# A change to a kernel

A Trainium2 kernel in Tile. Each change is traced through the code before it is run; then its result is given, and at the end why.

## The inputs

From the reference program:

~~~python
D_MODEL = 1024
BATCH = 1
SEQ = 1024
DEPTH = 1
PLE_DIM = 256
CONV_HEADS = 8
CONV_HEAD_DIM = 64
CONV_WIDTH = CONV_HEADS * CONV_HEAD_DIM
CONV_K = 3
MLA_HEADS = 8
Q_LORA = 256
KV_LORA = 128
QK_NOPE = 64
QK_ROPE = 32
V_HEAD = 64
MLA_WIDTH = MLA_HEADS * V_HEAD
D_MIX = CONV_WIDTH + MLA_WIDTH
D_IN = 3 * CONV_WIDTH + Q_LORA + KV_LORA + QK_ROPE
D_FF = 2816
FFN_CONV_K = 3
Q_BLOCK = 128
ROPE_THETA = 10000.0
EPS = 1e-6
kernel_name = "hybrid_shortconv_mla_convffn_ple"
_first_inputs = setup_inputs
_narrow_inputs = setup_inputs
~~~

The reference program's inputs, by name, type and shape:

~~~text
x: float32 [1, 1024, 1024]
p: float32 [1, 1, 1024, 256]
norm_mix_g: float32 [1, 1024]
w_in: float32 [1, 1024, 1952]
conv_w: float32 [1, 3, 512]
q_norm_g: float32 [1, 256]
w_uq: float32 [1, 256, 768]
kv_norm_g: float32 [1, 128]
w_ukv: float32 [1, 128, 1024]
w_o: float32 [1, 1024, 1024]
norm_ffn_g: float32 [1, 1024]
w_up: float32 [1, 1024, 5632]
ffn_conv_w: float32 [1, 3, 5632]
ffn_conv_b: float32 [1, 5632]
w_down: float32 [1, 2816, 1024]
ple_norm_g: float32 [1, 1024]
w_ple_gate: float32 [1, 1024, 1024]
w_ple_proj: float32 [1, 256, 1024]
final_norm_g: float32 [1024]
~~~

## The kernel

This version passes the check below. Lines that stand in the diff are not repeated here, as marked.

~~~python
from contextlib import ExitStack
import concourse.bass as bass
import concourse.tile as tile
from concourse import mybir
from concourse._compat import with_exitstack
F32 = mybir.dt.float32
FR = mybir.dt.float32r
AF = mybir.ActivationFunctionType
ALU = mybir.AluOpType
AX = mybir.AxisListType
P = 128
S = 1024
D = 1024
H = 8
NC_ = D // P
# ... lines 16 to 95 stand in the diff
        tt(out=s, in0=s, in1=v, op=ALU.mult)
        ts(out=s, in0=s, scalar1=-0.5, scalar2=1.5, op0=ALU.mult, op1=ALU.add)
# ... lines 98 to 116 stand in the diff
            act(out=t, in_=src, func=AF.Copy, scale=vc(w + 1))
        else:
            act(out=t, in_=src, func=AF.Identity, scale=vc(w + 1), bias=vc(bias))
# ... lines 120 to 247 stand in the diff
        mm(p, kvh[:, c], vwl, start=False, stop=False)
        mm(p, kvl[:, c], vwh, start=False, stop=True)
# ... lines 250 to 446 stand in the diff
    pos = np.arange(S, dtype=np.float32)
    inv = (np.float32(10000.0) ** (-np.arange(0, dim, 2, dtype=np.float32) / np.float32(dim))).astype(np.float32)
    ang = pos[None, :] * inv[:, None]
    cos, sin = np.cos(ang), np.sin(ang)
    c = np.zeros((P, S + P), np.float32)
    c[0:64, 0:S] = 1.0
    c[64:80, 0:S] = cos
    c[80:96, 0:S] = cos
    c[96:112, 0:S] = -sin
    c[112:128, 0:S] = sin
    c[:, S:] = np.eye(P, dtype=np.float32)
    return c
def kernel(**inputs):
    import numpy as np
    import concourse.bacc as bacc
    from concourse.bass_utils import run_bass_kernel_spmd
    a = {k: np.asarray(v) for k, v in inputs.items()}
    cat = np.concatenate
    def chunks(w):
        return w.reshape(-1, P, w.shape[1])
    def unit(w):
        return np.ascontiguousarray(chunks(w).transpose(1, 0, 2)).reshape(P, -1)
    def units_dk(w, per):
        k, n = w.shape[0] // P, w.shape[1] // P
        t = w.reshape(k, P, n // per, per, P).transpose(2, 1, 3, 0, 4)
        return [t[i].reshape(P, -1) for i in range(n // per)]
    w_in, w_o, w_up, w_dn = a["w_in"][0], a["w_o"][0], a["w_up"][0], a["w_down"][0]
    us = []
    for b in range(4):
        for o in (0, 1024, 512):
            us.append(unit(w_in[:, o + b * P:o + b * P + P]))
    us += units_dk(w_o[0:512], 2)
    us += units_dk(w_o[512:1024], 2)
# ... lines 480 to 488 stand in the diff
    us += units_dk(a["w_ple_proj"][0], 4)
    def swap(w):
        return cat([w[..., 16:32], w[..., 0:16]], -1)
    kr = w_in[:, 1920:1952]
    wlat = cat([w_in[:, 1536:1952], swap(kr)], 1).reshape(NC_, P, 448)
    uq = a["w_uq"][0].reshape(2, P, H, 96)
    uq = cat([uq, swap(uq[..., 64:96])], -1)
    uq = uq.reshape(2, P, 4, 256).transpose(2, 1, 0, 3).reshape(4, P, 512)
    ukv = a["w_ukv"][0].reshape(P, H, 2, 64).transpose(0, 2, 1, 3).reshape(P, 1024)
    def col(v):
        return v.reshape(-1, P).T
    def convw(w):
        n = w.shape[1] // P
        return w.reshape(3, n, P).transpose(2, 1, 0)
    fw = convw(a["ffn_conv_w"][0]).reshape(P, 2, NFF, 3).transpose(0, 2, 1, 3).reshape(P, -1)
    fb = col(a["ffn_conv_b"][0]).reshape(P, 2, NFF).transpose(0, 2, 1).reshape(P, -1)
    vecs = cat([col(a["norm_mix_g"][0]), col(a["norm_ffn_g"][0]), col(a["ple_norm_g"][0]),
                col(a["final_norm_g"]), col(a["q_norm_g"][0]), col(a["kv_norm_g"][0]),
                convw(a["conv_w"][0]).reshape(P, -1), fw, fb], 1)
    arrs = {
        "xT": a["x"][0].T.reshape(NC_, P, S),
# ... lines 510 to 515 stand in the diff
        "cst": _constants(),
    }
    nc = bacc.Bacc("TRN2", target_bir_lowering=False, num_devices=1, dynamic_dma_scratch_size=1024)
    arrays, args = {}, []
    for k, v in arrs.items():
        v = np.ascontiguousarray(v)
        assert v.dtype == np.float32
# ... lines 523 to 529 stand in the diff
    return np.ascontiguousarray(o.reshape(D, S).T).reshape(1, S, D)
~~~

## The check

Each version is built for the chip and then run in the instruction-level simulator with its race detector on. The run must end, and the outputs must be finite and agree with the reference within bounds. A version can fail by a data race, a semaphore race, a deadlock, NaN or inf, wrong values, a read of memory that it has not written, or a refusal by the build. The simulator fills memory that was never written with NaN and refuses most reads of bytes that still belong to an earlier tile. Tile gives a tile its slot at its first write; tiles of one tag take their slots in the order in which the code first writes them, while other ready work may be reordered; a deadlock over slots is found when the kernel is built.

## Change 1, to the kernel above

~~~diff
--- before.py
+++ after.py
@@ -16,80 +16,110 @@
 NFF = 22
 EPS = 1e-6
 SCALE = 96.0 ** -0.5
-GROUPS = [4, 4, 4, 4, 4, 2]
+GROUPS = [4, 4, 4, 4, 3, 3]
 V_MIX, V_FFN, V_PLE, V_FIN, V_Q, V_KV, V_CW, V_FW, V_FB = 0, 8, 16, 24, 32, 34, 35, 47, 179
 NV = 223
-U_CONV, U_OC, U_OM, U_UP, U_DN, U_GATE, U_PROJ, NU = 0, 12, 16, 20, 64, 86, 94, 96
+U_CONV, U_OC, U_OM, U_UP, U_GATE, U_PROJ = 0, 12, 16, 20, 64, 72
 @with_exitstack
-def tile_block(ctx, tc, xT, pT, wlat, wun, wuq, wukv, vecs, cst, out):
+def tile_block(ctx, tc, xT, pT, wlat, wun, wdn, wuq, wukv, vecs, cst, out):
     nc = tc.nc
     mm = nc.tensor.matmul
     act = nc.scalar.activation
     tt = nc.vector.tensor_tensor
+    ptt = nc.gpsimd.tensor_tensor
     stt = nc.vector.scalar_tensor_tensor
-    const = ctx.enter_context(tc.tile_pool(name="const", bufs=1, side="left"))
-    wp = ctx.enter_context(tc.tile_pool(name="wp", bufs=2, side="left"))
-    tmp = ctx.enter_context(tc.tile_pool(name="tmp", bufs=6, side="left"))
-    ps = ctx.enter_context(tc.tile_pool(name="ps", bufs=3, space=bass.MemoryType.PSUM))
-    dram = ctx.enter_context(tc.tile_pool(name="dram", bufs=1, space=bass.MemoryType.DRAM))
+    ctx.enter_context(tc.manual_schedule(engines={mybir.EngineType.PE}))
     def pool(name, side, bufs=1):
         st = ExitStack()
         p = st.enter_context(tc.tile_pool(name=name, bufs=bufs, side=side, reuse_waits="tile"))
         return p, st.close
-    def ft(nm="t"):
-        return tmp.tile([P, S], F32, name="tmp")
+    const, const_done = pool("const", "left")
+    wp, wp_done = pool("wp", "left", 2)
+    tmp, tmp_done = pool("tmp", "left", 4)
+    ps = ctx.enter_context(tc.tile_pool(name="ps", bufs=2, space=bass.MemoryType.PSUM))
+    dram = ctx.enter_context(tc.tile_pool(name="dram", bufs=1, space=bass.MemoryType.DRAM))
+    f = lambda t: t.bitcast(F32)
+    HALF = [slice(0, 512), slice(512, 1024)]
+    tpool = [tmp]
+    def ft(dt=F32, shape=None):
+        return tpool[0].tile(shape or [P, S], dt, name="tmp")
     def big():
         return ps.tile([P, S], F32, name="big")
     def small():
-        return ps.tile([P, 512], F32, name="small", bufs=2)
-    f = lambda t: t.bitcast(F32)
+        return ps.tile([P, 512], F32, name="small", bufs=4)
+    def halves(p):
+        return [p[:, s] for s in HALF]
+    def pieces(acc):
+        if isinstance(acc, list):
+            return [(acc[i], HALF[i]) for i in range(2)]
+        return [(acc, slice(0, S))]
+    clock = [0.0]
+    later = []
+    def defer(us, fn):
+        later.append((clock[0] + us, len(later), fn))
+    def tick(us):
+        clock[0] += us
+        while True:
+            due = [x for x in later if x[0] <= clock[0]]
+            if not due:
+                return
+            x = min(due)
+            later.remove(x)
+            x[2]()
+    def flush():
+        while later:
+            x = min(later)
+            later.remove(x)
+            x[2]()
     vec = const.tile([P, NV], F32, name="vec")
     nc.scalar.dma_start(out=vec, in_=vecs)
     ident = const.tile([P, P], F32, name="ident")
-    nc.scalar.dma_start(out=ident, in_=cst[:, S:S + P])
     ones = const.tile([P, 1], F32, name="ones")
     nc.vector.memset(ones, 1.0)
     onesr = const.tile([P, P], FR, name="onesr")
     nc.vector.memset(f(onesr), 1.0)
     def vc(i):
         return vec[:, i:i + 1]
+    def load_raw(src, n=1024, eng=None):
+        raw = wp.tile([P, n], F32, name="wraw", bufs=3)
+        (eng or nc.sync).dma_start(out=raw, in_=src)
+        return raw
     def load_unit(src, n=1024):
-        raw = wp.tile([P, n], F32, name="wraw", bufs=3)
-        nc.sync.dma_start(out=raw, in_=src)
+        raw = load_raw(src, n)
         wh = wp.tile([P, n], FR, name="whi")
         wl = wp.tile([P, n], FR, name="wlo")
         act(out=wh, in_=raw, func=AF.Copy)
-        nc.gpsimd.tensor_tensor(out=wl, in0=raw, in1=f(wh), op=ALU.subtract)
+        ptt(out=wl, in0=raw, in1=f(wh), op=ALU.subtract)
         return wh, wl
-    def gemm(p, wh, wl, xh, xl, first, last):
-        for h in range(2):
-            s = slice(h * 512, h * 512 + 512)
-            mm(p[:, s], wh, xh[:, s], start=first, stop=False)
-        for h in range(2):
-            s = slice(h * 512, h * 512 + 512)
-            mm(p[:, s], wh, xl[:, s], start=False, stop=False)
-        for h in range(2):
-            s = slice(h * 512, h * 512 + 512)
-            mm(p[:, s], wl, xh[:, s], start=False, stop=last)
-    def unit_gemm(u, xh, xl):
-        wh, wl = load_unit(wun[u])
-        p = big()
-        n = len(xh)
-        for k in range(n):
-            c = slice(k * P, k * P + P)
-            gemm(p, wh[:, c], wl[:, c], xh[k], xl[k], k == 0, k == n - 1)
-        return p
-    def rbc(ss, dim, name):
+    def gemm(acc, wh, wl, xh, xl, first, last, sl=HALF):
+        hv = acc if isinstance(acc, list) else halves(acc)
+        for p, s in zip(hv, sl):
+            mm(p, wh, xh[:, s], start=first, stop=False)
+        for p, s in zip(hv, sl):
+            mm(p, wh, xl[:, s], start=False, stop=False)
+        for p, s in zip(hv, sl):
+            mm(p, wl, xh[:, s], start=False, stop=last)
+        tick(0.648 * len(sl))
+    def blocks(acc, w, base, xh, xl, ks, n):
+        for k in ks:
+            c = slice((base + k) * P, (base + k) * P + P)
+            gemm(acc, w[0][:, c], w[1][:, c], xh[k], xl[k], k == 0, k == n - 1)
+    def unit_gemm(u, xh, xl, acc=None):
+        w = load_unit(wun[u])
+        acc = acc or big()
+        blocks(acc, w, 0, xh, xl, range(8), 8)
+        return acc
+    def rbc_a(ss, dim, n=8):
         p8 = small()
-        for t in range(8):
+        for t in range(n):
             mm(p8[:, t:t + 1], ss[:, t * P:t * P + P], ones, start=True, stop=True)
-        v = const.tile([P, 8], F32, name="rv", bufs=2)
-        s = const.tile([P, 8], F32, name="rs", bufs=2)
-        y = const.tile([P, 8], F32, name="ry", bufs=2)
-        yh = const.tile([P, 8], FR, name="ryh", bufs=2)
-        yl = const.tile([P, 8], F32, name="ryl", bufs=2)
+        v = const.tile([P, 8], F32, name="rv", bufs=2)[:, 0:n]
+        s = const.tile([P, 8], F32, name="rs", bufs=2)[:, 0:n]
+        y = const.tile([P, 8], F32, name="ry", bufs=2)[:, 0:n]
+        yh = const.tile([P, 8], FR, name="ryh", bufs=2)[:, 0:n]
+        yl = const.tile([P, 8], F32, name="ryl", bufs=2)[:, 0:n]
         ts = nc.vector.tensor_scalar
-        ts(out=v, in0=p8[:, 0:8], scalar1=1.0 / dim, scalar2=EPS, op0=ALU.mult, op1=ALU.add)
+        ts(out=v, in0=p8[:, 0:n], scalar1=1.0 / dim, scalar2=EPS, op0=ALU.mult, op1=ALU.add)
         act(out=s, in_=v, func=AF.Sqrt)
         nc.vector.reciprocal(out=y, in_=s)
         tt(out=s, in0=y, in1=y, op=ALU.mult)
@@ -98,19 +128,28 @@
         tt(out=y, in0=y, in1=s, op=ALU.mult)
         nc.vector.tensor_copy(out=yh, in_=y)
         tt(out=yl, in0=y, in1=f(yh), op=ALU.subtract)
-        dh = tmp.tile([P, 8, P], FR, name="tmp")
-        dl = tmp.tile([P, 8, P], FR, name="tmp")
-        idb = ident.unsqueeze(1).to_broadcast([P, 8, P])
-        tt(out=dh, in0=idb, in1=f(yh).unsqueeze(2).to_broadcast([P, 8, P]), op=ALU.mult)
-        nc.gpsimd.tensor_tensor(out=dl, in0=idb, in1=yl.unsqueeze(2).to_broadcast([P, 8, P]), op=ALU.mult)
-        pb = big()
-        for h in range(2):
-            mm(pb[:, h * 512:h * 512 + 512], onesr, dh[:, h * 4:h * 4 + 4, :], start=True, stop=False)
-        for h in range(2):
-            mm(pb[:, h * 512:h * 512 + 512], onesr, dl[:, h * 4:h * 4 + 4, :], start=False, stop=True)
-        r = const.tile([P, S], F32, name="rbc", bufs=2)
-        nc.scalar.copy(out=r, in_=pb)
+        dh = ft(FR, [P, 8, P])[:, 0:n]
+        dl = ft(FR, [P, 8, P])[:, 0:n]
+        idb = ident.unsqueeze(1).to_broadcast([P, n, P])
+        tt(out=dh, in0=idb, in1=f(yh).unsqueeze(2).to_broadcast([P, n, P]), op=ALU.mult)
+        tt(out=dl, in0=idb, in1=yl.unsqueeze(2).to_broadcast([P, n, P]), op=ALU.mult)
+        return dh, dl
+    def rbc_b(dh, dl, pl, n=8):
+        r = pl.tile([P, S], F32, name="rbc")[:, 0:n * P] if pl else None
+        for h in range(n // 4):
+            p = small()
+            c = slice(h * 4, h * 4 + 4)
+            mm(p, onesr, dh[:, c, :], start=True, stop=False)
+            mm(p, onesr, dl[:, c, :], start=False, stop=True)
+            if pl is None:
+                return p
+            nc.scalar.copy(out=r[:, HALF[h]], in_=p)
         return r
+    def rbc(ss, dim, pl, wait_a, wait_b, then, n=8):
+        def a():
+            dh, dl = rbc_a(ss, dim, n)
+            defer(wait_b, lambda: then(rbc_b(dh, dl, pl, n)))
+        defer(wait_a, a)
     def conv3(src, w, bias):
         t = ft()
         if bias is None:
@@ -120,128 +159,144 @@
         stt(out=t[:, 1:S], in0=src[:, 0:S - 1], scalar=vc(w), in1=t[:, 1:S], op0=ALU.mult, op1=ALU.add)
         stt(out=t[:, 0:S - 1], in0=src[:, 1:S], scalar=vc(w + 2), in1=t[:, 0:S - 1], op0=ALU.mult, op1=ALU.add)
         return t
-    def split(src, hi, lo):
+    def split(src, hi, lo, eng=None):
         nc.scalar.copy(out=hi, in_=src)
-        nc.gpsimd.tensor_tensor(out=lo, in0=src, in1=f(hi), op=ALU.subtract)
+        (eng or nc.gpsimd).tensor_tensor(out=lo, in0=src, in1=f(hi), op=ALU.subtract)
     def split_gain(x, g, hi, lo):
         act(out=hi, in_=x, func=AF.Copy, scale=g)
         stt(out=lo, in0=x, scalar=g, in1=f(hi), op0=ALU.mult, op1=ALU.subtract)
-    def square_acc(ss, x, first):
+    def square_acc(ss, x, first, eng=None):
         if first:
             act(out=ss, in_=x, func=AF.Square)
         else:
-            q = ft()
+            q = ft()[:, 0:x.shape[1]]
             act(out=q, in_=x, func=AF.Square)
-            nc.gpsimd.tensor_tensor(out=ss, in0=ss, in1=q, op=ALU.add)
+            (eng or nc.gpsimd).tensor_tensor(out=ss, in0=ss, in1=q, op=ALU.add)
+    def times(out_, acc, b):
+        for p, s in pieces(acc):
+            tt(out=out_[:, s], in0=p, in1=b[:, s], op=ALU.mult)
     latp, lat_done = pool("latp", "left")
-    ycp, yc_done = pool("ycp", "right")
     hp, h_done = pool("hp", "right")
     rawp, raw_done = pool("rawp", "right")
+    qh = [latp.tile([P, S], FR, name=f"qh{i}") for i in range(2)]
+    ql = [latp.tile([P, S], FR, name=f"ql{i}") for i in range(2)]
+    kvh = latp.tile([P, S], FR, name="kvh")
+    kvl = latp.tile([P, S], FR, name="kvl")
     T = latp.tile([P, S], F32, name="ropet")
-    nc.scalar.dma_start(out=T, in_=cst[:, 0:S])
+    kth = [latp.tile([P, S], FR, name=f"kth{i}") for i in range(3)]
+    ktl = [latp.tile([P, S], FR, name=f"ktl{i}") for i in range(3)]
     hh = [hp.tile([P, S], FR, name=f"hh{c}") for c in range(NC_)]
     hl = [hp.tile([P, S], FR, name=f"hl{c}") for c in range(NC_)]
     ss = rawp.tile([P, S], F32, name="ss")
     pq = [big(), big()]
-    pkv = big()
+    pkv = [small(), small()]
     pkr = [small(), small()]
     for c in range(NC_):
         x = ft()
         nc.sync.dma_start(out=x, in_=xT[c])
-        raw = wp.tile([P, 448], F32, name="wraw", bufs=3)
-        nc.scalar.dma_start(out=raw, in_=wlat[c])
+        raw = load_raw(wlat[c], 448, nc.scalar if c == 0 else nc.sync)
+        if c == 1:
+            nc.sync.dma_start(out=ident, in_=cst[:, S:S + P])
         wh = wp.tile([P, 512], FR, name="whi")
         wl = wp.tile([P, 384], FR, name="wlo")
         nc.vector.tensor_copy(out=wh[:, 0:384], in_=raw[:, 0:384])
         nc.vector.tensor_copy(out=wh[:, 448:512], in_=raw[:, 384:448])
+        split_gain(x, vc(V_MIX + c), hh[c], hl[c])
         tt(out=wl, in0=raw[:, 0:384], in1=f(wh)[:, 0:384], op=ALU.subtract)
         tt(out=wh[:, 384:448], in0=raw[:, 384:448], in1=f(wh)[:, 448:512], op=ALU.subtract)
-        split_gain(x, vc(V_MIX + c), hh[c], hl[c])
         square_acc(ss, x, c == 0)
         a, z = c == 0, c == NC_ - 1
         gemm(pq[0], wh[:, 0:128], wl[:, 0:128], hh[c], hl[c], a, z)
         gemm(pq[1], wh[:, 128:256], wl[:, 128:256], hh[c], hl[c], a, z)
         gemm(pkv, wh[:, 256:384], wl[:, 256:384], hh[c], hl[c], a, z)
         for h in range(2):
-            mm(pkr[h], wh[:, 384:512], hh[c][:, h * 512:h * 512 + 512], start=a, stop=False)
+            mm(pkr[h], wh[:, 384:512], hh[c][:, HALF[h]], start=a, stop=False)
         for h in range(2):
-            mm(pkr[h], wh[:, 384:512], hl[c][:, h * 512:h * 512 + 512], start=False, stop=z)
+            mm(pkr[h], wh[:, 384:512], hl[c][:, HALF[h]], start=False, stop=z)
+        tick(0.87)
+    nc.sync.dma_start(out=T, in_=cst[:, 0:S])
     rawq = [rawp.tile([P, S], F32, name=f"rawq{i}") for i in range(2)]
     rawkv = rawp.tile([P, S], F32, name="rawkv")
     rawkr = rawp.tile([P, S], F32, name="rawkr")
-    for i in range(2):
-        nc.scalar.copy(out=rawq[i], in_=pq[i])
-    nc.vector.tensor_copy(out=rawkv, in_=pkv)
+    nc.vector.tensor_copy(out=rawq[0], in_=pq[0])
+    nc.scalar.copy(out=rawq[1], in_=pq[1])
     krt = ft()
     for h in range(2):
-        s = slice(h * 512, h * 512 + 512)
+        s = HALF[h]
+        nc.scalar.copy(out=rawkv[:, s], in_=pkv[h])
         nc.scalar.copy(out=krt[64:128, s], in_=pkr[h][0:64])
         tt(out=rawkr[64:128, s], in0=pkr[h][64:128], in1=krt[64:128, s], op=ALU.add)
-    r1 = rbc(ss, D, "mix")
-    qh = [latp.tile([P, S], FR, name=f"qh{i}") for i in range(2)]
-    ql = [latp.tile([P, S], FR, name=f"ql{i}") for i in range(2)]
-    kvh = latp.tile([P, S], FR, name="kvh")
-    kvl = latp.tile([P, S], FR, name="kvl")
-    kth = [latp.tile([P, S], FR, name=f"kth{i}") for i in range(2)]
-    ktl = [latp.tile([P, S], FR, name=f"ktl{i}") for i in range(2)]
-    def lat_scale():
-        for t in rawq + [rawkv]:
-            nc.gpsimd.tensor_tensor(out=t, in0=t, in1=r1, op=ALU.mult)
-        tt(out=rawkr[64:128], in0=rawkr[64:128], in1=r1[64:128], op=ALU.mult)
+    def lat_norm(rows, dim, g, his, los):
+        ssx = ft()
+        for i, t in enumerate(rows):
+            square_acc(ssx, t, i == 0)
+        def then(r):
+            for i, t in enumerate(rows):
+                stt(out=t, in0=t, scalar=vc(g + i), in1=r, op0=ALU.mult, op1=ALU.mult)
+                split(t, his[i], los[i])
+        rbc(ssx, dim, rawp, 8.0, 8.0, then)
+    r1 = [None]
+    def lat_q():
+        for t in rawq:
+            ptt(out=t, in0=t, in1=r1[0], op=ALU.mult)
+        lat_norm(rawq, 256, V_Q, qh, ql)
+    def lat_kv():
+        ptt(out=rawkv, in0=rawkv, in1=r1[0], op=ALU.mult)
+        lat_norm([rawkv], 128, V_KV, [kvh], [kvl])
+    def lat_kr():
+        tt(out=rawkr[64:128], in0=rawkr[64:128], in1=r1[0][64:128], op=ALU.mult)
         tt(out=rawkr[64:128], in0=rawkr[64:128], in1=T[64:128], op=ALU.mult)
         sw = ft()
         nc.scalar.copy(out=sw[64:96], in_=rawkr[96:128])
         nc.scalar.copy(out=sw[96:128], in_=rawkr[64:96])
         tt(out=sw[64:128], in0=sw[64:128], in1=rawkr[64:128], op=ALU.add)
-        for i in range(2):
-            nc.scalar.copy(out=kth[i][64:128], in_=sw[64:128])
-            tt(out=ktl[i][64:128], in0=sw[64:128], in1=f(kth[i])[64:128], op=ALU.subtract)
-    def lat_norm(rows, dim, g, his, los):
-        ssx = ft()
-        for i, t in enumerate(rows):
-            square_acc(ssx, t, i == 0)
-        r = rbc(ssx, dim, "lat")
-        for i, t in enumerate(rows):
-            stt(out=t, in0=t, scalar=vc(g + i), in1=r, op0=ALU.mult, op1=ALU.mult)
-            split(t, his[i], los[i])
+        nc.scalar.copy(out=kth[0][64:128], in_=sw[64:128])
+        tt(out=ktl[0][64:128], in0=sw[64:128], in1=f(kth[0])[64:128], op=ALU.subtract)
+        for i in range(1, 3):
+            nc.vector.tensor_copy(out=kth[i][64:128], in_=f(kth[0])[64:128])
+            nc.vector.tensor_copy(out=ktl[i][64:128], in_=f(ktl[0])[64:128])
+    def set_r1(r):
+        r1[0] = r
+        defer(12, lat_q)
+        defer(36, lat_kr)
+        defer(44, lat_kv)
+    rbc(ss, D, hp, 4.0, 4.5, set_r1)
+    ycp, yc_done = pool("ycp", "left")
     yh, yl = [], []
     for b in range(4):
         pc = unit_gemm(U_CONV + 3 * b, hh, hl)
         t0 = ft()
-        tt(out=t0, in0=pc, in1=r1, op=ALU.mult)
+        times(t0, pc, r1[0])
         pg = unit_gemm(U_CONV + 3 * b + 1, hh, hl)
-        nc.gpsimd.tensor_tensor(out=t0, in0=t0, in1=r1, op=ALU.mult)
+        ptt(out=t0, in0=t0, in1=r1[0], op=ALU.mult)
         tt(out=t0, in0=pg, in1=t0, op=ALU.mult)
         t1 = conv3(t0, V_CW + 3 * b, None)
-        if b == 0:
-            lat_scale()
+        ptt(out=t1, in0=t1, in1=r1[0], op=ALU.mult)
         pb = unit_gemm(U_CONV + 3 * b + 2, hh, hl)
-        nc.gpsimd.tensor_tensor(out=t1, in0=t1, in1=r1, op=ALU.mult)
         tt(out=t1, in0=pb, in1=t1, op=ALU.mult)
         a = ycp.tile([P, S], FR, name=f"ych{b}")
         z = ycp.tile([P, S], FR, name=f"ycl{b}")
         split(t1, a, z)
         yh.append(a)
         yl.append(z)
-        if b == 0:
-            lat_norm(rawq, 256, V_Q, qh, ql)
-        if b == 1:
-            lat_norm([rawkv], 128, V_KV, [kvh], [kvl])
+    flush()
     raw_done()
     h_done()
-    atp, at_done = pool("atp", "left")
+    yp, y_done = pool("yp", "right")
+    atp, at_done = pool("atp", "right")
+    YH = [yp.tile([P, S], FR, name=f"ymh{i}") for i in range(4)]
+    YL = [yp.tile([P, S], FR, name=f"yml{i}") for i in range(4)]
     V = [atp.tile([P, H, P], FR, name=f"v{k}") for k in range(8)]
     kwh = atp.tile([P, 512], FR, name="kwh")
     kwl = atp.tile([P, 512], FR, name="kwl")
-    raw = wp.tile([P, 1024], F32, name="wraw", bufs=3)
-    nc.sync.dma_start(out=raw, in_=wukv)
+    raw = load_raw(wukv)
     vwh = wp.tile([P, 512], FR, name="whi")
     vwl = wp.tile([P, 512], FR, name="wlo")
+    nc.scalar.copy(out=vwh, in_=raw[:, 512:1024])
+    ptt(out=vwl, in0=raw[:, 512:1024], in1=f(vwh), op=ALU.subtract)
     nc.scalar.copy(out=kwh, in_=raw[:, 0:512])
-    nc.gpsimd.tensor_tensor(out=kwl, in0=raw[:, 0:512], in1=f(kwh), op=ALU.subtract)
-    nc.scalar.copy(out=vwh, in_=raw[:, 512:1024])
-    nc.gpsimd.tensor_tensor(out=vwl, in0=raw[:, 512:1024], in1=f(vwh), op=ALU.subtract)
-    for k in range(8):
+    ptt(out=kwl, in0=raw[:, 0:512], in1=f(kwh), op=ALU.subtract)
+    def v_chunk(k):
         c = slice(k * P, k * P + P)
         p = small()
         mm(p, kvh[:, c], vwh, start=True, stop=False)
@@ -250,197 +305,265 @@
         p3 = p.rearrange("p (h v) -> p h v", v=64)
         nc.scalar.copy(out=V[k][:, :, 0:64], in_=p3)
         tt(out=V[k][:, :, 64:128], in0=p3, in1=f(V[k])[:, :, 0:64], op=ALU.subtract)
-    x1d = dram.tile([NC_, P, S], F32, name="x1d")
-    for u in range(4):
-        wh, wl = load_unit(wun[U_OC + u])
-        for j in range(2):
-            d = 2 * u + j
-            x = ft()
-            nc.sync.dma_start(out=x, in_=xT[d])
-            p = big()
-            for k in range(4):
-                c = slice((j * 4 + k) * P, (j * 4 + k) * P + P)
-                gemm(p, wh[:, c], wl[:, c], yh[k], yl[k], k == 0, k == 3)
-            tt(out=x, in0=p, in1=x, op=ALU.add)
-            nc.scalar.dma_start(out=x1d[d], in_=x)
-    yc_done()
-    ymp, ym_done = pool("ymp", "right")
-    ptp, pt_done = pool("ptp", "right", 2)
-    qtp, qt_done = pool("qtp", "left", 2)
-    Y = [ymp.tile([P, S], F32, name=f"y{i}") for i in range(4)]
+        tick(0.65)
+    def k_pair(h):
+        p = big()
+        c = slice(h * 64, h * 64 + P)
+        gemm(p, kwh[:, c], kwl[:, c], kvh, kvl, True, True)
+        for i in range(2):
+            b = (h + i) % 3
+            src = p[i * 64:i * 64 + 64]
+            nc.scalar.copy(out=kth[b][0:64], in_=src)
+            tt(out=ktl[b][0:64], in0=src, in1=f(kth[b])[0:64], op=ALU.subtract)
     uq = [None]
-    def head_operands(h):
+    def q_head(h):
         if h % 2 == 0:
-            p = big()
-            c = slice(h * 64, h * 64 + P)
-            for n in range(2):
-                s = slice(n * 512, n * 512 + 512)
-                mm(p[:, s], kwh[:, c], kvh[:, s], start=True, stop=False)
-                mm(p[:, s], kwh[:, c], kvl[:, s], start=False, stop=False)
-                mm(p[:, s], kwl[:, c], kvh[:, s], start=False, stop=True)
-            for i in range(2):
-                nc.scalar.copy(out=kth[i][0:64], in_=p[i * 64:i * 64 + 64])
-                tt(out=ktl[i][0:64], in0=p[i * 64:i * 64 + 64], in1=f(kth[i])[0:64], op=ALU.subtract)
             uq[0] = load_unit(wuq[h // 2], 512)
+        p = big()
         wh, wl = uq[0]
-        p = big()
         for k in range(2):
             c = slice(k * 256 + (h % 2) * P, k * 256 + (h % 2) * P + P)
             gemm(p, wh[:, c], wl[:, c], qh[k], ql[k], k == 0, k == 1)
         q = ft()
-        a = qtp.tile([P, S], FR, name="qth")
-        z = qtp.tile([P, S], FR, name="qtl")
+        a = atp.tile([P, S], FR, name="qth", bufs=2)
+        z = atp.tile([P, S], FR, name="qtl", bufs=2)
         tt(out=q, in0=p, in1=T, op=ALU.mult)
         split(q, a, z)
         return a, z
-    for h in range(H):
-        qa, qz = head_operands(h)
-        ka, kz = kth[h % 2], ktl[h % 2]
-        for qq in range(4):
-            pth = ptp.tile([P, 8, 256], FR, name="pth")
-            ptl = ptp.tile([P, 8, 256], FR, name="ptl")
-            for j in range(2):
-                c = slice(qq * 256 + j * P, qq * 256 + j * P + P)
-                p = big()
-                for n in range(2):
-                    s = slice(n * 512, n * 512 + 512)
-                    mm(p[:, s], qa[:, c], ka[:, s], start=True, stop=False)
-                for n in range(2):
-                    s = slice(n * 512, n * 512 + 512)
-                    mm(p[:, s], qa[:, c], kz[:, s], start=False, stop=False)
-                for n in range(2):
-                    s = slice(n * 512, n * 512 + 512)
-                    mm(p[:, s], qz[:, c], ka[:, s], start=False, stop=True)
-                m = const.tile([P, 1], F32, name="mx", bufs=4)
-                su = const.tile([P, 1], F32, name="sm", bufs=4)
-                nc.vector.tensor_reduce(m, p, AX.X, ALU.max)
-                nc.vector.tensor_scalar(out=m, in0=m, scalar1=-SCALE, scalar2=None, op0=ALU.mult)
-                e = ft()
-                act(out=e, in_=p, func=AF.Exp, bias=m, scale=SCALE, accum_out=su)
-                nc.vector.reciprocal(out=su, in_=su)
-                nc.vector.tensor_scalar(out=e, in0=e, scalar1=su, scalar2=None, op0=ALU.mult)
-                t = big().rearrange("p (k q) -> p k q", q=P)
-                for k in range(8):
-                    nc.tensor.transpose(t[:, k, :], e[:, k * P:k * P + P], ident)
-                qs = slice(j * P, j * P + P)
-                nc.scalar.copy(out=pth[:, :, qs], in_=t)
-                tt(out=ptl[:, :, qs], in0=t, in1=f(pth)[:, :, qs], op=ALU.subtract)
-            o = small()[:, 0:256]
-            for k in range(8):
-                if k < 7:
-                    mm(o, V[k][:, h, :], pth[:, k, :], start=k == 0, stop=False)
-                mm(o[0:64], V[k][:, h, 0:64], ptl[:, k, :], start=False, stop=False)
-            mm(o, V[7][:, h, :], pth[:, 7, :], start=False, stop=True)
-            b = (h % 2) * 64
-            ys = Y[h // 2][b:b + 64, qq * 256:qq * 256 + 256]
-            nc.scalar.copy(out=ys, in_=o[64:128])
-            tt(out=ys, in0=o[0:64], in1=ys, op=ALU.add)
-    qt_done()
+    qT = {}
+    x1d = dram.tile([NC_, P, S], F32, name="x1d")
+    for k in range(4):
+        v_chunk(k)
+    for d in range(NC_):
+        if d % 2 == 0:
+            w = load_unit(wun[U_OC + d // 2])
+        x = ft()
+        nc.sync.dma_start(out=x, in_=xT[d])
+        p = big()
+        blocks(p, w, d % 2 * 4, yh, yl, range(4), 4)
+        tt(out=x, in0=p, in1=x, op=ALU.add)
+        nc.sync.dma_start(out=x1d[d], in_=x)
+        if d < 4:
+            v_chunk(4 + d)
+        if d == 4:
+            k_pair(0)
+        if d == 5:
+            qT[0] = q_head(0)
+    yc_done()
+    ptp, pt_done = pool("ptp", "left", 2)
+    E_ = {}
+    PT = {}
+    def scores(i):
+        h = i // 8
+        c = slice(i % 8 * P, i % 8 * P + P)
+        qa, qz = qT[h]
+        ka, kz = kth[h % 3], ktl[h % 3]
+        p = big()
+        for s in HALF:
+            mm(p[:, s], qa[:, c], ka[:, s], start=True, stop=False)
+        for s in HALF:
+            mm(p[:, s], qa[:, c], kz[:, s], start=False, stop=False)
+        for s in HALF:
+            mm(p[:, s], qz[:, c], ka[:, s], start=False, stop=True)
+        m = const.tile([P, 1], F32, name="mx", bufs=4)
+        su = const.tile([P, 1], F32, name="sm", bufs=4)
+        nc.vector.tensor_reduce(m, p, AX.X, ALU.max)
+        nc.vector.tensor_scalar(out=m, in0=m, scalar1=-SCALE, scalar2=None, op0=ALU.mult)
+        e = ft()
+        act(out=e, in_=p, func=AF.Exp, bias=m, scale=SCALE, accum_out=su)
+        nc.vector.reciprocal(out=su, in_=su)
+        if i % 8 in (0, 2, 3, 5, 6):
+            act(out=e, in_=e, func=AF.Copy, scale=su)
+        else:
+            nc.vector.tensor_scalar(out=e, in0=e, scalar1=su, scalar2=None, op0=ALU.mult)
+        E_[i] = e
+        tick(1.3)
+    def transposes(i):
+        if i % 2 == 0:
+            PT[i // 2] = (ptp.tile([P, 8, 256], FR, name="pth"), ptp.tile([P, 8, 256], FR, name="ptl"))
+        pth, ptl = PT[i // 2]
+        e = E_.pop(i)
+        qs = slice(i % 2 * P, i % 2 * P + P)
+        for g in range(2):
+            t = small().rearrange("p (k q) -> p k q", q=P)
+            for k in range(4):
+                nc.tensor.transpose(t[:, k, :], e[:, (g * 4 + k) * P:(g * 4 + k) * P + P], ident)
+            ks = slice(g * 4, g * 4 + 4)
+            nc.scalar.copy(out=pth[:, ks, qs], in_=t)
+            tt(out=ptl[:, ks, qs], in0=t, in1=f(pth)[:, ks, qs], op=ALU.subtract)
+        tick(0.87)
+    def values(j):
+        h = j // 4
+        pth, ptl = PT.pop(j)
+        o = small()[:, 0:256]
+        for k in range(8):
+            if k < 7:
+                mm(o, V[k][:, h, :], pth[:, k, :], start=k == 0, stop=False)
+            mm(o[0:64], V[k][:, h, 0:64], ptl[:, k, :], start=False, stop=False)
+        mm(o, V[7][:, h, :], pth[:, 7, :], start=False, stop=True)
+        b = slice(h % 2 * 64, h % 2 * 64 + 64)
+        c = slice(j % 4 * 256, j % 4 * 256 + 256)
+        y = yp.tile([P, 256], F32, name="yt", bufs=3)
+        nc.scalar.copy(out=y[b], in_=o[64:128])
+        tt(out=y[b], in0=o[0:64], in1=y[b], op=ALU.add)
+        nc.vector.tensor_copy(out=YH[h // 2][b, c], in_=y[b])
+        ptt(out=YL[h // 2][b, c], in0=y[b], in1=f(YH[h // 2])[b, c], op=ALU.subtract)
+        tick(1.75)
+    NT = 8 * H
+    scores(0)
+    for i in range(NT):
+        h = i // 8
+        if i + 1 < NT:
+            scores(i + 1)
+        transposes(i)
+        if i % 2 == 0 and i >= 2:
+            values(i // 2 - 1)
+        if i % 8 == 3 and h % 2 == 1 and h < H - 1:
+            k_pair(h + 1)
+        if i % 8 == 5 and h < H - 1:
+            qT[h + 1] = q_head(h + 1)
     at_done()
+    pt_done()
     lat_done()
-    pt_done()
     xp, x_done = pool("xp", "left")
-    yhp, yh_done = pool("yhp", "right")
     x1 = [xp.tile([P, S], F32, name=f"x{c}") for c in range(NC_)]
     for d in range(NC_):
         nc.sync.dma_start(out=x1[d], in_=x1d[d])
-    yh = [yhp.tile([P, S], FR, name=f"ymh{i}") for i in range(4)]
-    yl = [yhp.tile([P, S], FR, name=f"yml{i}") for i in range(4)]
-    for i in range(4):
-        split(Y[i], yh[i], yl[i])
+    accs = {}
+    ws = {}
+    def out_mla(d, ks):
+        if d % 2 == 0 and ks[0] == 0:
+            ws[d // 2] = load_unit(wun[U_OM + d // 2])
+        if d not in accs:
+            accs[d] = [small(), small()] if d == 2 else big()
+        blocks(accs[d], ws[d // 2], d % 2 * 4, YH, YL, ks, 4)
+    out_mla(0, [0, 1, 2])
+    out_mla(1, [0, 1, 2])
+    values(NT // 2 - 1)
+    out_mla(2, [0, 1, 2])
     ss = xp.tile([P, S], F32, name="ss")
     hh = [xp.tile([P, S], FR, name=f"hh{c}") for c in range(NC_)]
     hl = [xp.tile([P, S], FR, name=f"hl{c}") for c in range(NC_)]
-    for u in range(4):
-        wh, wl = load_unit(wun[U_OM + u])
-        for j in range(2):
-            d = 2 * u + j
-            p = big()
-            for k in range(4):
-                c = slice((j * 4 + k) * P, (j * 4 + k) * P + P)
-                gemm(p, wh[:, c], wl[:, c], yh[k], yl[k], k == 0, k == 3)
-            tt(out=x1[d], in0=p, in1=x1[d], op=ALU.add)
-            split_gain(x1[d], vc(V_FFN + d), hh[d], hl[d])
-            square_acc(ss, x1[d], d == 0)
-    yh_done()
-    ym_done()
+    for d in range(NC_):
+        out_mla(d, [3] if d < 3 else [0, 1, 2, 3])
+        for p, s in pieces(accs[d]):
+            tt(out=x1[d][:, s], in0=p, in1=x1[d][:, s], op=ALU.add)
+        split_gain(x1[d], vc(V_FFN + d), hh[d], hl[d])
+        square_acc(ss, x1[d], d == 0)
+    y_done()
     gp, g_done = pool("gp", "right", 6)
-    r2 = []
+    tmpb, tmpb_done = pool("tmpb", "right", 4)
+    tpools = [tmp, tmpb]
+    cnt = [0]
+    r2 = [None]
+    pend = []
+    def ff_evac(c, j, acc, ab):
+        a = ft()
+        times(a, acc, r2[0])
+        ab.append(conv3(a, V_FW + 3 * (2 * c + j), V_FB + 2 * c + j))
+        if j == 0:
+            act(out=ab[0], in_=ab[0], func=AF.Silu)
+        else:
+            g, u = ab
+            tt(out=g, in0=g, in1=u, op=ALU.mult)
+            a = gp.tile([P, S], FR, name="guh")
+            z = gp.tile([P, S], FR, name="gul")
+            split(g, a, z)
+            done[c] = (a, z)
     def ff_chunk(c):
         ab = []
+        tpool[0] = tmpb if c % 2 else tmp
         for j in range(2):
-            p = unit_gemm(U_UP + 2 * c + j, hh, hl)
-            if not r2:
-                r2.append(rbc(ss, D, "ffn"))
-            a = ft()
-            tt(out=a, in0=p, in1=r2[0], op=ALU.mult)
-            ab.append(conv3(a, V_FW + 3 * (2 * c + j), V_FB + 2 * c + j))
-        g, u = ab
-        act(out=g, in_=g, func=AF.Silu)
-        tt(out=g, in0=g, in1=u, op=ALU.mult)
-        a = gp.tile([P, S], FR, name="guh")
-        z = gp.tile([P, S], FR, name="gul")
-        split(g, a, z)
-        return a, z
+            acc = unit_gemm(U_UP + 2 * c + j, hh, hl, [small(), small()] if c == 1 and j == 0 else None)
+            if r2[0] is None:
+                pend.append((c, j, acc, ab))
+            else:
+                ff_evac(c, j, acc, ab)
+    def set_r2(r):
+        r2[0] = r
+        while pend:
+            ff_evac(*pend.pop(0))
     done = {}
+    rbc(ss, D, xp, 8.5, 5.0, set_r2)
     nxt = 0
-    un = U_DN
+    col = 0
     c0 = 0
-    for n in GROUPS:
-        while nxt < min(c0 + n + 1, NFF):
-            done[nxt] = ff_chunk(nxt)
+    for g, n in enumerate(GROUPS):
+        last = g == len(GROUPS) - 1
+        ahead = c0 + n + 1 if g < len(GROUPS) - 2 else NFF
+        while nxt < ahead:
+            ff_chunk(nxt)
             nxt += 1
-        per = 8 // n
-        for u in range(NC_ // per):
-            wh, wl = load_unit(wun[un])
-            un += 1
-            for j in range(per):
-                d = u * per + j
-                p = big()
-                for k in range(n):
-                    c = slice((j * n + k) * P, (j * n + k) * P + P)
-                    gemm(p, wh[:, c], wl[:, c], done[c0 + k][0], done[c0 + k][1], k == 0, k == n - 1)
-                tt(out=x1[d], in0=p, in1=x1[d], op=ALU.add)
+        for d in range(NC_):
+            if d % 2 == 0:
+                w = load_unit(wdn[:, col:col + 2 * n * P], 2 * n * P)
+                col += 2 * n * P
+            p = big()
+            blocks(p, w, d % 2 * n, [done[c0 + k][0] for k in range(n)], [done[c0 + k][1] for k in range(n)], range(n), n)
+            tt(out=x1[d], in0=p, in1=x1[d], op=ALU.add)
+            if last:
+                if d == 0:
+                    ss = xp.tile([P, S], F32, name="ss")
+                    hh, hl = [], []
+                hh.append(xp.tile([P, S], FR, name=f"hh{d}"))
+                hl.append(xp.tile([P, S], FR, name=f"hl{d}"))
+                split_gain(x1[d], vc(V_PLE + d), hh[d], hl[d])
+                square_acc(ss, x1[d], d == 0)
         c0 += n
-    g_done()
-    pp, p_done = pool("pp", "right")
-    ph = [pp.tile([P, S], FR, name=f"ph{i}") for i in range(2)]
-    pl = [pp.tile([P, S], FR, name=f"pl{i}") for i in range(2)]
+    ph = [gp.tile([P, S], FR, name="guh") for i in range(2)]
+    pl = [gp.tile([P, S], FR, name="gul") for i in range(2)]
     for i in range(2):
         t = ft()
         nc.sync.dma_start(out=t, in_=pT[i])
         split(t, ph[i], pl[i])
-    ss = xp.tile([P, S], F32, name="ss")
-    hh = [xp.tile([P, S], FR, name=f"hh{c}") for c in range(NC_)]
-    hl = [xp.tile([P, S], FR, name=f"hl{c}") for c in range(NC_)]
-    for d in range(NC_):
-        split_gain(x1[d], vc(V_PLE + d), hh[d], hl[d])
-        square_acc(ss, x1[d], d == 0)
-    r3 = None
-    sf = pp.tile([P, S], F32, name="sf")
-    for d in range(NC_):
-        p = unit_gemm(U_GATE + d, hh, hl)
-        if r3 is None:
-            r3 = rbc(ss, D, "ple")
-        if d % 4 == 0:
-            pwh, pwl = load_unit(wun[U_PROJ + d // 4])
-        g = ft()
-        tt(out=g, in0=p, in1=r3, op=ALU.mult)
+    r3 = [None]
+    gp_pend = []
+    sf = [xp.tile([P, 512], F32, name=f"sf{i}") for i in range(2)]
+    def gate_evac(h, d, p):
+        s = HALF[h]
+        g = ft()[:, 0:512]
+        tt(out=g, in0=p[:, HALF[0]], in1=r3[0][:, s], op=ALU.mult)
         act(out=g, in_=g, func=AF.Sigmoid)
-        p = big()
-        for k in range(2):
-            c = slice(((d % 4) * 2 + k) * P, ((d % 4) * 2 + k) * P + P)
-            gemm(p, pwh[:, c], pwl[:, c], ph[k], pl[k], k == 0, k == 1)
-        tt(out=g, in0=p, in1=g, op=ALU.mult)
-        tt(out=x1[d], in0=x1[d], in1=g, op=ALU.add)
-        square_acc(sf, x1[d], d == 0)
-    r4 = rbc(sf, D, "fin")
-    for d in range(NC_):
-        o = ft()
-        stt(out=o, in0=x1[d], scalar=vc(V_FIN + d), in1=r4, op0=ALU.mult, op1=ALU.mult)
-        nc.sync.dma_start(out=out[d], in_=o)
-    p_done()
+        tt(out=g, in0=p[:, HALF[1]], in1=g, op=ALU.mult)
+        tt(out=x1[d][:, s], in0=x1[d][:, s], in1=g, op=ALU.add)
+        square_acc(sf[h], x1[d][:, s], d == 0, nc.vector)
+    def set_r3(r):
+        r3[0] = r
+        while gp_pend:
+            gate_evac(*gp_pend.pop(0))
+    def final(h):
+        def run(r):
+            for d in range(NC_):
+                o = ft()[:, 0:512]
+                stt(out=o, in0=x1[d][:, HALF[h]], scalar=vc(V_FIN + d), in1=r, op0=ALU.mult, op1=ALU.mult)
+                nc.sync.dma_start(out=out[d][:, HALF[h]], in_=o)
+        return run
+    rbc(ss, D, xp, 8.0, 4.0, set_r3)
+    for h in range(2):
+        s = HALF[h]
+        for d in range(NC_):
+            w = load_unit(wun[U_GATE + d])
+            if d % 4 == 0:
+                wj = load_unit(wun[U_PROJ + d // 4])
+            p = big()
+            for k in range(2):
+                c = slice((d % 4 * 2 + k) * P, (d % 4 * 2 + k) * P + P)
+                gemm([p[:, HALF[1]]], wj[0][:, c], wj[1][:, c], ph[k], pl[k], k == 0, k == 1, [s])
+            for k in range(NC_):
+                c = slice(k * P, k * P + P)
+                gemm([p[:, HALF[0]]], w[0][:, c], w[1][:, c], hh[k], hl[k], k == 0, k == NC_ - 1, [s])
+            if r3[0] is None:
+                gp_pend.append((h, d, p))
+            else:
+                gate_evac(h, d, p)
+        rbc(sf[h], D, None, 5.0, 5.0, final(h), 4)
+    flush()
+    tmpb_done()
+    g_done()
     x_done()
+    tmp_done()
+    wp_done()
+    const_done()
 def _constants():
     import numpy as np
     dim = 32
@@ -480,9 +603,10 @@
     for c in range(NFF):
         for o in (0, NFF * P):
             us.append(unit(w_up[:, o + c * P:o + c * P + P]))
+    dn = []
     c0 = 0
     for n in GROUPS:
-        us += units_dk(w_dn[c0 * P:(c0 + n) * P], 8 // n)
+        dn += units_dk(w_dn[c0 * P:(c0 + n) * P], 2)
         c0 += n
     for d in range(NC_):
         us.append(unit(a["w_ple_gate"][0][:, d * P:d * P + P]))
@@ -510,6 +634,7 @@
         "pT": a["p"][0, 0].T.reshape(2, P, S),
         "wlat": wlat,
         "wun": np.stack(us),
+        "wdn": cat(dn, 1),
         "wuq": uq,
         "wukv": ukv,
         "vecs": vecs,
@@ -523,7 +648,7 @@
         arrays[f"in_{k}_dram"] = v
         args.append(nc.dram_tensor(f"in_{k}_dram", v.shape, F32, kind="ExternalInput").ap())
     args.append(nc.dram_tensor("out_0_dram", (NC_, P, S), F32, kind="ExternalOutput").ap())
-    with tile.TileContext(nc) as tc:
+    with tile.TileContext(nc, schedule_with_timeline_sim=True) as tc:
         tile_block(tc, *args)
     r = run_bass_kernel_spmd(nc, [arrays], core_ids=[0])
     o = r.results[0]["out_0_dram"]
~~~

### Trace

1. Hunks in order.
- Hunk 1: `GROUPS` becomes 4,4,4,4,3,3; unit indices shift; new argument `wdn`; `manual_schedule` on PE; `tmp` bufs 6→4; PSUM `big` 2 slots, `small` 4; deferred tracing by `defer/tick/flush`; `rbc` is split into `rbc_a`/`rbc_b`.
- Hunk 2: `dl` moves to VectorE; `rbc_b` uses `small` and a tag `rbc` in the caller's pool.
- Hunk 3: `pkv` becomes two `small`; three `kth/ktl`; the latent norms are deferred; `ycp` moves left; `yp`, `atp` on the right.
- Hunk 4: attention pipelined (`scores`, `transposes`, `values`); `out_mla` started early; FFN and gate evacuations pending on `r2`, `r3`; `tmpb`; gate by halves.
- Host hunks: `wdn` packing, `schedule_with_timeline_sim`.

2. Constants. Units: 12+4+4+44 = 64 = `U_GATE`, +8 = 72 = `U_PROJ`. `wdn` columns: per group 4 units of `2*n*P`, total 22·1024; `col` advances the same way, with layout (per, k) matching `d % 2 * n`. PSUM: 2×2 + 4×1 = 8 banks. The first loop holds `pq` (2 big) and `pkv`, `pkr` (4 small); all are evacuated before `rbc_a` asks for `p8`.

3. Is `r1[0]` set when `times(t0, pc, r1[0])` is traced? The clock after the first loop is 8·(3·1.296+0.87) = 38.06. `a` is due at 42.06 and fires at the fourth gemm of the first unit, 43.25. `set_r1` is due at 47.75 and fires at the eighth gemm, 48.43, still inside `unit_gemm`. It is set in time.

4. `lat_q` is due at 60.43, `lat_kr` at 84.43, `lat_kv` at 92.43; a block b spans 31.1. During b=0's `pb`, `t1`, `ssx` and `q` take three `tmp` slots. `rbc_a` fires at 69.17, the last gemm of `pb`: `dh`, `dl` need two slots with `t1`, `ssx` live; `q` and `t0` are released, so four suffice. `lat_kv` fires in b=1's `pb`; its `dh`, `dl` come in b=2's `pc` and are released in `pg`, before `conv3` asks. The tag `rbc` in `rawp` has one slot, and the q result is consumed before the kv one is written.

5. Key buffers. `k_pair(h)` writes `(h+i) % 3`. Called at head h (odd) for h+1, h+2, it writes (h+1)%3 and (h+2)%3, never h%3. Head 1 uses 1 while 2 and 0 are written; head 5 uses 2 while 0 and 1 are written. `k_pair(h+1)` comes at i%8==3 and the first score of h+1 at i%8==7. Rows 64:128 of all three are written by `lat_kr`, copies through `f(...)` starting at partition 64 on both sides.

6. `ptp` has 2 slots: `transposes(2)` takes PT[1], `values(0)` frees PT[0], then `transposes(4)` takes PT[2]. At most two are live. `yt` is written and read only on rows `b`.

7. Pool closing order. After the loop come `at_done()`, `pt_done()`, `lat_done()`, then `xp` opens on the left and `x1` is loaded. The loop's last `values` call is at i=62, `values(30)`. `values(NT // 2 - 1)` = `values(31)` is traced after these closes. It reads `V[k]` (from `atp`) and `pth, ptl = PT.pop(31)` (from `ptp`), both tiles of closed pools. Does a line keep these bytes alive? A tile's release depends on all its accessors, and pools carry `reuse_waits="tile"`. Whether releases are formed at pool close or at context exit is not said; the Trainium skill does not say either.

8. Which bytes does `xp` overlap? Per partition, `latp` holds qh, ql (4), kvh, kvl (2), T, kth, ktl (6): 13 tiles = 52 KiB. `ptp` stands after it, where `ycp` stood: 2 tags × 2 × 8 KiB = 32 KiB, offsets 52–84. `xp` begins at offset 0: `x1` covers 0–32 KiB, inside old `latp`. `ss` 32–36, `hh`, `hl` 36–100, which covers `ptp`. These tiles are created after `values(31)` is traced, and are first written after `out_mla(d,[3])`, which reads `YH[3]`, which `values(31)` produces. So on data alone the PT bytes are overwritten only after the read. The old `atp` bytes are reused in part by the upper end of `xp` (the last `hl` tiles among them), first written after the same read, and by `gp`, `tmpb`, later still. No physical overwrite precedes the read; what remains is whether the builder accepts access to a tile whose pool is closed. No printed line settles it, and the old code never did this.

9. `out_mla` slots. `load_unit` for `ws[0]` and `ws[1]` takes both `whi` slots; `ws[2]` at d=4 needs `ws[0]` free, done at d=1's k=3. `accs[0]`, `accs[1]` hold both `big`; `values` takes one `small`, `accs[2]` two. `start` at k==0 and `stop` at k==3 hold across the split; each accumulator has banks of its own.

10. FFN. `rbc(ss, D, xp, 8.5, 5.0)`: `a` fires at gemm 7 of unit (0,0) (9.07); `set_r2` is due at 14.07, gemm 11 (14.26), in unit (0,1). (0,0) is pending and then evacuated; (0,1) evacuates directly. `tmp`: `dh`, `dl` are freed, then a, g, a, u fit four slots. `guh` count: g=0 makes 5; g=1 makes chunks 5–8 with 4 live, 5; g=3 makes up to chunk 16; g=4 makes 17–21 with 16 live, 6 = bufs. `ph` then takes slots freed by group 4.

11. Space in the FFN phase, in KiB. `xp`: 32+4+64+4 (`rbc`)+4 (`sf`) = 108. `gp` 48, `tmpb` 16, `tmp` 16, `wp` 12+8+8 = 28. Sum 216 = 221184 B. `const`: vec 892→896, ident 512, onesr 512, ones 32, five tags × 2 × 32 = 320, mx and sm 256; about 2528 B. Total about 223712 B against 229376 − 1024 = 228352 B. It fits. Attention: left 44+2.5+52+32, right `yp` 35 and `atp` 32+4+16 = 52; 217.5 KiB, which also fits.

12. Gate phase. Per d the ticks are 10×0.648 = 6.48. `a` fires at 8.42; `set_r3` is due at 12.42 and fires at 12.96, the last gemm of d=1; only d=0 is pending, so two `big` suffice. `whi` slots: `w` for d=0 and `wj` fill both; d=1's `w` reuses the first. At d=4, `w` is loaded, then a new `wj` needs the old one free; its last read was d=3. In `final(0)`, `r` is a PSUM `small`, one PSUM input to `stt`. Gate and projection use separate banks of `p`. `final(0)` reads `x1[:, HALF[0]]`, complete after h=0; `tpool[0]` is `tmpb` (c=21), closed only after `flush()`.

13. Weighing. Slots, indices, deferred timings and space close. The one irregular access is `values(NT // 2 - 1)`, reading `V` and `pth/ptl` after `at_done()` and `pt_done()`. Tiles whose pools have closed are released, and an instruction traced on them afterwards is most likely rejected by the builder before any simulation. If accepted, step 8 shows the bytes intact and the run would likely pass. The forecast is a refusal by the build.

Verdict before the run: the build refuses it (chance of passing: 35 in 100).

### Result

The version passed the check.

## Why change 1 passed

A near version deadlocked:

~~~text
DeadlockException: Deadlock detected!
Tile rbc_9517 (needed by I-9521, InstTensorCopy from kernel.py::146) is waiting for a slot of tag 'rbc' (without tag= or offset=, a tile's tag is its name) of pool 'xp' (bufs=1); all of that tag's slots are held by rbc_9121.
Tile big_9617 (needed by I-9618, InstMatmult from kernel.py::97) is waiting for a slot of tag 'big' (without tag= or offset=, a tile's tag is its name) of pool 'ps' (bufs=2); all of that tag's slots are held by big_9498, big_9572.
[cut]
~~~

From that version to this one:

~~~diff
--- before.py
+++ after.py
@@ -557,5 +557,5 @@
             else:
                 gate_evac(h, d, p)
-        rbc(sf[h], D, xp if h == 0 else None, 5.0, 5.0, final(h), 4)
+        rbc(sf[h], D, None, 5.0, 5.0, final(h), 4)
     flush()
     tmpb_done()
~~~

The place at issue is the tag `rbc` in `xp`, which has one slot. `r3` holds it until `gate_evac(1, 7, ...)` reads `r3[0][:, s]`, while the norm for `final(0)` is traced earlier: `rbc_b` fires 16 gemms into h=1 (10.37), inside d=1.

The near version passed `xp` for h=0, so `pl.tile([P, S], F32, name="rbc")` asked for that slot. The message states the rule: a tile's tag is its name, with bufs=1. rbc_9517 waits on rbc_9121, likely `r3`. The message is cut, so the rest of the cycle is likely: `o = ft()` of `final(0)` needs `r` and precedes `g = ft()` of `gate_evac(1, 1, ...)` in tag `tmp`. The holders big_9498 and big_9572 (likely d=1, d=2) are then never evacuated, big_9617 gets no slot, and `r3` is never released.

`rbc(sf[h], D, None, 5.0, 5.0, final(h), 4)` removes the request: `if pl is None: return p` hands over a `small` PSUM tile, a tag with four slots that only the norms use in this phase.

The read of `V`, `pth`, `ptl` after `at_done()` and `pt_done()` stands in this version and was accepted; these pools carry `reuse_waits="tile"`. A chip run: not run.

The trace in hindsight. Step 13 went wrong: "an instruction traced on them afterwards is most likely rejected by the builder". This assumed that closing a pool releases its tiles, although step 7 had left that open and had noted that release depends on all accessors, and `reuse_waits="tile"` is printed. Step 8 found no overwrite before the read and no printed line on the builder's side, so nothing printed pointed to a refusal.

Step 12 checked `r` of `final(0)` only as a PSUM operand. No step counted the `rbc` slot in `xp` against `r3`'s reads in h=1.

Step 4 has two false times. `lat_q` fires at 61.39, so its `rbc_a` is due at 69.39 and fires at 70.46, the first gemm of b=1's `pc`, not at 69.17; `split(t1, a, z)` of b=0 is traced by then, so `t1` need not be counted as live beside `dh`, `dl`. The kv `rbc_b` is due at 109.57 and fires at 110.64, the last gemm of b=2's `pc`, not in `pg`. Four `tmp` slots still suffice.

To carry over. When a deferred helper allocates a named tile in a one-slot pool, find the last read of the tag's current holder and check that it does not depend on work queued behind the new tile. A read traced after a pool with `reuse_waits="tile"` is closed was accepted here and is not by itself grounds to forecast a refusal.
